# A change to a kernel

A Trainium2 kernel in raw Bass. Each change is traced through the code before it is run; then its result is given, and at the end why.

## The inputs

From the reference program:

~~~python
D_MODEL = 1024
BATCH = 1
SEQ = 512
DEPTH = 1
NSA_HEADS = 8
NSA_KV_GROUPS = 2
NSA_HPG = NSA_HEADS // NSA_KV_GROUPS
NSA_HEAD_DIM = 64
CMP_BLOCK = 32
CMP_STRIDE = 16
CMP_HIDDEN = 256
SLC_BLOCK = 64
SLC_COUNT = 16
WINDOW = 512
Q_BLOCK = 128
ROPE_THETA = 500000.0
ROPE_DIM = NSA_HEAD_DIM // 4
RET_HEADS = 4
RET_HEAD_DIM = 128
RET_CHUNK = 128
RET_ROT_BASE = 10000.0
MLP_HIDDEN = 4 * D_MODEL
NORM_EPS = 1e-6
NEG = -1e30
BIG = 1e30
NSA_Q_W = NSA_HEADS * NSA_HEAD_DIM
NSA_KV_W = NSA_KV_GROUPS * NSA_HEAD_DIM
RET_W = RET_HEADS * RET_HEAD_DIM
IN_SIZES = (NSA_Q_W, NSA_KV_W, NSA_KV_W, NSA_KV_W, NSA_KV_W, NSA_KV_W, NSA_KV_W, 3 * NSA_HEADS,
            RET_W, RET_W, RET_W, RET_W, D_MODEL, D_MODEL)
IN_WIDTH = sum(IN_SIZES)
CHUNK = 64
HEAD_DIM = 64
FOX_HEADS = 8
DSA_HEADS = 8
IDX_HEADS = 8
IDX_DIM = 32
TOPK_MAX = 256
ROPE_FRACTION = 4
D_FF = 2816
N_SUBLAYERS = 3
FOX_WIDTH = FOX_HEADS * HEAD_DIM
DSA_WIDTH = DSA_HEADS * HEAD_DIM
D_IN = sum(IN_SIZES_2)
def setup_inputs(seed=0):
    out = dict(first_inputs(seed))
    for name, value in second_inputs(seed + 1).items():
        if name != "x":
            out[name + "_2"] = value
    return out
def setup_inputs(seed=0):
    import zlib
    import numpy as np
    out = dict(_drawn_inputs(seed))
    spreads = {}
    factors = {'norm_mix': 3.777,
     'cmp_pos_k': 8.0,
     'cmp_pos_v': 3.876,
     'norm_mlp': 3.072,
     'norm_final': 2.802,
     'ada_b_2': 3.493,
     'norm_g_2': 4.241,
     'fox_f_bias_2': 64.0,
     'fox_qk_g_2': 8.0,
     'dsa_qk_g_2': 8.0}
    for name, (base, spread) in spreads.items():
        noise = np.random.default_rng([zlib.crc32(name.encode()), seed]).standard_normal(out[name].shape)
        drawn = base * np.exp(spread * noise) if base else spread * noise
        out[name] = jnp.asarray(drawn.astype(out[name].dtype))
    for name, factor in factors.items():
        out[name] = (out[name] * factor).astype(out[name].dtype)
    return out
~~~

## The kernel

This version passes the check below. Parts that the changes do not touch are left out, as marked.

~~~python
import math
from contextlib import ExitStack
import numpy as np
import concourse.bass as bass
from concourse import mybir
F32 = mybir.dt.float32
F32R = mybir.dt.float32r
I32 = mybir.dt.int32
ALU = mybir.AluOpType
ACT = mybir.ActivationFunctionType
AX = mybir.AxisListType.X
P = 128
S = 512
NT = S // P
D = 1024
KD = D // P
SLAB = 1024
SLOTS = 4
ADA_SLOTS = 6
EPS = 1e-6
NEG = -1e30
TAKEN = -2e30
MAGIC = 12582912.0
TOPK = min(256, S // 4)
# ... lines 25 to 27 left out
MLP_H = 4096
FFN_H = 2816
N_CMP = (S - 32) // 16 + 1
CMP_S = 16
C_ID, C_MEAN, C_HD128, C_HD64, C_PN, C_PR, C_PI, C_CAUSAL, C_ADM, C_CMP, C_MISC = [i * P for i in range(11)]
C_AV = C_MISC
C_INV = C_MISC + NT
C_EPS = C_INV + 4
C_END = C_EPS + 1
V_MIX, V_MLP, V_FINAL, V_G2, V_C, V_ADAB = 0, 8, 16, 24, 48, 56
V2_PEK, V2_PEV, V2_FQ, V2_FK, V2_DQ, V2_DK, V2_N = 0, 16, 32, 33, 34, 35, 36
def weight_stream():
    at, n = {}, 0
    for name, count in (("nsa", 10), ("rq", 4), ("cmpk", 4), ("rk", 4), ("cmpv", 4), ("rvg", 8), ("mix1", 24), ("out1", 8),
                        ("up0", 16), ("down0", 16), ("up1", 16), ("down1", 16),
                        ("f1up0", 24), ("f1down0", 12), ("f1up1", 20), ("f1down1", 10),
                        ("fox", 8), ("dsa", 11), ("mix2", 24), ("out2", 8),
                        ("f2up0", 24), ("f2down0", 12), ("f2up1", 20), ("f2down1", 10)):
        at[name] = n
        n += count
    return at, n
AT, N_SLABS = weight_stream()
def proj_blocks():
    rope = lambda t, i, trig, perm, scale=1.0: ("rope", t, i, trig, perm, scale)
    nsa = [("B", W1["q"] + 128 * b, 256, True, [rope("qT", 2 * b + c, 0, C_PN, 0.125) for c in range(2)]) for b in range(2)]
# ... lines 53 to 88 left out
def mix_kernel(nc, T, out):
    with ExitStack() as ctx:
        def sem(name):
            return ctx.enter_context(nc.semaphore(name))
        base = 16512
        used = [base]
        def sb(name, shape, dt=F32, at=None):
            size = int(np.prod(shape[1:])) * 4
            if at is None:
                at = used[0]
                used[0] += (size + 31) // 32 * 32
                assert used[0] <= 229344, used[0]
            return nc.alloc_sbuf_tensor_at(name, list(shape), dt, offset=at)
        KB = 1024
# ... lines 103 to 108 left out
        R = used[0]
# ... lines 110 to 117 left out
        rqT, rkT, qT, srg, kvT, rv = (t4(n, a) for n, a in (("rqT", 0), ("rkT", 8), ("qT", 16), ("srg", 24),
                                                         ("kvT", 32), ("rv", 44)))
        vrow = sb("vrow", [P, NT, 256], F32, R + 40 * KB)
        dmat = t4("dmat", 52)
        gates = sb("gates", [P, NT, 24], F32, R + 60 * KB)
        kcmpT = sb("kcmpT", [P, 32], F32, R + 61 * KB)
        vcmp = sb("vcmp", [32, P], F32, R + 61 * KB + 128)
# ... lines 125 to 140 left out
        FT = sb("FT", [8, S], F32, R + 44 * KB)
# ... lines 142 to 144 left out
        cst = sb("cst", [P, C_END])
# ... lines 146 to 159 left out
        PT = sb("PT", [P, 2, S])
        SQ = [Pb[:, 0, :], Pb[:, 1, :], PT[:, 0, :], PT[:, 1, :]]
# ... lines 162 to 165 left out
        SQUARES = [st[:, 0, :], st[:, 1, :], st[:, 2, :], st[:, 3, :], tmp[:, 2, :], tmp[:, 3, :], st[:, 0, :], st[:, 1, :]]
# ... lines 167 to 175 left out
        PB4 = [Pb[:, 0, :], Pb[:, 1, :], st[:, 2, :], st[:, 3, :]]
        PT4 = [PT[:, 0, :], PT[:, 1, :], st[:, 0, :], st[:, 1, :]]
        BUF = dict(rqT=rqT, rkT=rkT, qT=qT, srg=srg, kvT=kvT, rv=rv, vrow=vrow, fqT=fqT, fkT=fkT, dqT=dqT, fv=fv,
                   iqT=iqT, ikT=ikT, dkT=dkT)
        ps = ctx.enter_context(nc.psum_tensor("ps", [P, 8, S], F32))
        col = lambda c, n=1: cst[:, c:c + n]
        ident = cst[:, C_ID:C_ID + P]
        def ada_slot(u):
            n = u % ADA_SLOTS
            return adaw[:, n, :] if n < 4 else trig[:, n - 4, :, :].rearrange("p a n -> p (a n)")
        def modsum(b):
            return tmp[:, 2 * (b % 2):2 * (b % 2) + 2, :].rearrange("p a n -> p (a n)")
# ... lines 188 to 223 left out
        BL = dict(zip(("nsa", "rq", "rk", "rvg", "fox", "dsa"), proj_blocks()))
        PLAN = {name: plan_projection(b) for name, b in BL.items()}
# ... lines 226 to 234 left out
        PEND = dict(zip(BL, [*list(P0.values())[1:], p]))
        GEND = dict(zip(BL, [*list(G0.values())[1:], g]))
        post_event, last_event = {}, {}
        for name in BL:
            p = P0[name]
            for turn in PLAN[name][1]:
                for kind, v in turn:
                    post_event[name, kind, v] = p
                    last_event[name, v] = p
                    p += 1
        SLOT_FREE = {}
        slot_event = {}
        for name in BL:
            for v in range(len(PLAN[name][0])):
                SLOT_FREE[name, v] = slot_event.get(v % 4, -1) + 1
                slot_event[v % 4] = last_event[name, v]
        MS_EVENT = {}
        n_ms = {}
        for name in BL:
            for turn in PLAN[name][1]:
                for kind, v in turn:
                    if kind == "ms":
                        n_ms[name, v] = len(MS_EVENT)
                        MS_EVENT[len(MS_EVENT)] = post_event[name, kind, v]
        post_ms = lambda name, v: n_ms[name, v]
        N_ROW_DMAS = 13
        OUT_DONE = {}
        mm = 0
        for name, blocks in BL.items():
            g, s = G0[name], AT[name]
            for b in blocks:
                s += {"A": 2, "B": 2, "K": 1, "G": 0}[b[0]]
                for x in range(n_out[b[0]]):
                    if b[0] != "G" and x == {"A": 3, "B": 1, "K": 3}[b[0]]:
                        OUT_DONE[g] = (w_used, s)
                    else:
                        mm += 1
                        OUT_DONE[g] = (pj_mm, mm)
                    g += 1
        DOWN_DONE = {}
        X_BEFORE_NORM = [0, 8, 24, 32, 48, 56]
        X_BEFORE_DOWN = dict(out1=8, down0=16, down1=24, f1down0=40, f1down1=48, out2=56, f2down0=64, f2down1=72)
        H_NORM = {0: 0, 1: 1, 3: 2, 4: 3, 5: 4}
        GAIN = {0: vec[:, V_MIX:V_MIX + 8], 1: vec[:, V_MLP:V_MLP + 8], 2: vec[:, V_FINAL:V_FINAL + 8],
                3: geff[:, 0:8], 4: geff[:, 8:16], 5: geff[:, 16:24]}
        SHIFT = {3: mod[:, 0:8], 4: mod[:, 24:32], 5: mod[:, 48:56]}
        QKG = {0: V2_FQ, 1: V2_FK, 2: V2_DQ, 3: V2_DK}
        DOWN_K = dict(down0=16, down1=16, f1down0=12, f1down1=10, f2down0=12, f2down1=10, out1=8, out2=8)
        for d, name in enumerate(X_BEFORE_DOWN):
            for m in range(KD):
                DOWN_DONE[name, m] = (dn_done, 7 * d + m + 1) if m < KD - 1 else (w_used, AT[name] + DOWN_K[name])
        def gate_done(b, n, br, c):
            return (mx_g, 8 * b + 2 * n + br + 1) if c == 0 else (w_used, AT[("mix1", "mix2")[b]] + 6 * n + 3 * br + 2)
        def branch_done(b, n, br, c):
            return (mx_p, 8 * b + 2 * n + br + 1) if c == 0 else (w_used, AT[("mix1", "mix2")[b]] + 6 * n + 3 * br + 3)
        def nsa_steps():
            out_ = []
            for c in range(4):
                for g in range(2):
                    for i in range(NT):
                        rows_ = slice(64 * g, 64 * g + 64)
                        head = 4 * g + c
                        q = qT[rows_, c, i * P:(i + 1) * P]
                        for b, (k, v) in enumerate((
                                (kcmpT[rows_, 0:N_CMP], [vcmp[0:N_CMP, 64 * g:64 * g + 64]]),
                                (kvT[rows_, 2, 0:(i + 1) * P], [vrow[:, j, 64 * g:64 * g + 64] for j in range(i + 1)]),
                                (kvT[rows_, 3, 0:(i + 1) * P],
                                 [vrow[:, j, 128 + 64 * g:192 + 64 * g] for j in range(i + 1)]))):
                            out_.append(dict(q=q, k=k, v=v, n=k.shape[-1], i=i, c=c, half=g, mask="cmp" if b == 0 else "causal",
                                             gate=gates[:, i, 3 * head + b:3 * head + b + 1], first=b == 0, last=b == 2,
                                             av=col(C_AV + i) if b == 0 else None))
            return out_
        def fox_steps():
            return [dict(q=fqT[64 * g:64 * g + 64, c, i * P:(i + 1) * P], k=fkT[64 * g:64 * g + 64, c, 0:(i + 1) * P],
                         v=[fv[:, j, 64 * (2 * c + g):64 * (2 * c + g) + 64] for j in range(i + 1)], n=(i + 1) * P, i=i, c=c,
                         half=g, mask="fox", head=2 * c + g, gate=None, av=None, first=True, last=True)
                    for c in range(4) for g in range(2) for i in range(NT)]
        def dsa_steps():
            return [dict(q=dqT[64 * g:64 * g + 64, c, i * P:(i + 1) * P], k=dkT[64 * g:64 * g + 64, 0, 0:(i + 1) * P],
                         v=[dvrow[:, j, :] for j in range(i + 1)], n=(i + 1) * P, i=i, c=c, half=g, mask="dsa",
                         gate=None, av=None, first=True, last=True)
                    for c in range(4) for g in range(2) for i in reversed(range(NT))]
        def fox_dsa_steps():
            return fox_steps() + [{**t, "c": t["c"] + 4} for t in dsa_steps()]
        STEPS = {"nsa": nsa_steps(), "fd": fox_dsa_steps()}
        N_SELECT = 2 + 2 * (TOPK // 8)
        SELECT_AT = [(12, 21), (22, 28), (28, 34)]
        at_qk, at_max, at_exp, at_rcp, at_nrm, at_tr, at_pt, at_pv, at_hi, at_done = (
            {ph: sem(f"{ph}_{w}") for ph in STEPS} for w in ("qk", "max", "exp", "rcp", "nrm", "tr", "pt", "pv", "hi", "done"))
        N_CH = {"nsa": 4, "fd": 8}
        OUT = {"nsa": [[O1["a"][k][:, c, :] for c in range(4)] for k in range(2)],
               "fd": [[O2["ab"[c // 4]][k][:, c % 4, :] for c in range(8)] for k in range(2)]}
        CHUNK_END = {ph: [max(s for s, t in enumerate(steps) if t["c"] == c) for c in range(N_CH[ph])]
                     for ph, steps in STEPS.items()}
        LAG = dict(max=1, exp=2, rcp=3, diag=4, turn=5, copy=6, values=7, out_hi=8, out_lo=9)
        ROUNDS = {ph: len(steps) + LAG["values"] for ph, steps in STEPS.items()}
        MOD_STEP = {11 * b + 14: b for b in range(9)}
        UNITS = [(i, (h,)) for i in (3, 2) for h in range(8)] + [(1, (h, h + 4)) for h in range(4)]
        UNIT_AT = {4 * (u // 3) + u % 3: u for u in range(len(UNITS))}
        SUMS = [0]
        for i, hs in UNITS:
            SUMS.append(SUMS[-1] + len(hs))
        ONES = col(C_AV + 1)
        def by_group(t, slot, c):
            return t[:, slot, :].rearrange("p (k g c d) -> p c k g d", k=4, g=2, c=2)[:, c]
        def by_head(t, slot, c):
            return t[:, slot, :].rearrange("p (k c g d) -> p c k g d", k=4, g=2, c=2)[:, c]
        block = ctx.enter_context(nc.Block())
        @block.sync
        def _(sp):
            def load(s, src, after=None):
                slot = AT_SLOT(s)
                if after is not None:
                    sp.wait_ge(w_split, after)
                if len(src.shape) == 4:
                    for g in range(2):
                        dst = raw[:, slot, :].rearrange("p (k g n) -> p k g n", k=src.shape[1], g=2)[:, :, g, :]
                        sp.dma_start(dst, src[:, :, g, :]).then_inc(w_landed[slot], 16)
                    return
                for a in (0, 64):
                    dst = raw[a:a + 64, slot, :]
                    if len(src.shape) == 3:
                        dst = dst.rearrange("p (k n) -> p k n", k=src.shape[1])
                    sp.dma_start(dst, src[a:a + 64]).then_inc(w_landed[slot], 16)
            def AT_SLOT(s):
                return s % SLOTS
            def load_next(s, src):
                load(s, src, s - SLOTS + 1 if s >= SLOTS else None)
            def cols(w, k0, c0, stride):
                v = w[k0 * P:(k0 + 4) * P, :].rearrange("(k p) n -> p k n", p=P)
                if stride == P:
                    return v[:, :, c0:c0 + 256]
                return v[:, :, c0:c0 + 2 * stride].rearrange("p k (g n) -> p k g n", n=stride)[:, :, :, 0:P]
            def load_projection(name, w, start=0, end=N_SLABS):
                s = AT[name]
                for b in BL[name]:
                    if b[0] in "AB":
                        for q in range(2):
                            if start <= s - AT[name] < end:
                                load_next(s, cols(w, 4 * q, b[1], b[2]))
                            s += 1
                    elif b[0] == "K":
                        load_next(s, w.rearrange("(k p) n -> p k n", p=P)[:, :, b[1]:b[1] + P])
                        s += 1
            def load_mix(name, w, ga, gb, wa, wb, heads_apart, start, end):
                s = AT[name]
                for n in range(4):
                    for gate, wp, apart in ((ga, wa, heads_apart), (gb, wb, False)):
                        for q in range(2):
                            if start <= s - AT[name] < end:
# ... lines 385 to 398 left out
            def load_rows(name, w, k0):
                s0 = AT[name]
                K = DOWN_K[name]
# ... lines 402 to 412 left out
            def load_up(name, c0, ws):
# ... lines 414 to 419 left out
                with sp.Fori(0, n) as i:
                    for j, (w, q, b) in enumerate(body):
                        sp.wait_ge(w_split, i * 4 + (s0 + j - SLOTS + 1))
                        v = w[4 * q * P:4 * (q + 1) * P, :].rearrange("(k p) n -> p k n", p=P)
# ... lines 424 to 427 left out
            w_in, w_in_2 = T["w_in"][0], T["w_in_2"][0]
            load_projection("nsa", w_in)
            def load_cmp(name, w):
                v = w.rearrange("(s p) n -> p s n", p=P)
                for q in range(4):
                    load_next(AT[name] + q, v[:, 4 * q:4 * q + 4, :])
# ... lines 434 to 437 left out
            load_projection("rvg", w_in)
            mix1 = ("mix1", w_in, W1["ga"], W1["gb"], T["w_proj_a"][0], T["w_proj_b"][0], True)
            load_mix(*mix1, 0, SLOTS)
            ada = T["ada_w_2"][0]
# ... lines 442 to 455 left out
            def load_ffn(f, w1, w3, w2):
                for h in range(2):
                    load_up(f"{f}up{h}", 1536 * h, [w1, w3])
                    load_rows(f"{f}down{h}", w2, 12 * h)
# ... lines 460 to 470 left out
        def _(pool):
            def low(s, i=None):
                slot = s % SLOTS
                pool.wait_ge(w_hi, s + 1 if i is None else i * SLOTS + (s + 1))
                parts = [(wlo[:, slot, :], raw[:, slot, :], whi[:, slot, :])]
                if i is None and s < 4:
                    parts = [(by_head(wlo, slot, c), by_group(raw, slot, c), by_head(whi, slot, c)) for c in range(2)]
                for lo, src, hi in parts:
                    last = pool.tensor_tensor(lo, src, hi.bitcast(F32), ALU.subtract)
                last.then_inc(w_split, 1)
            def lows(start, end):
                with pool.Fori(0, (end - start) // SLOTS) as i:
                    for j in range(SLOTS):
                        low(start + j, i)
                for s in range(end - (end - start) % SLOTS, end):
                    low(s)
            def retention():
                for h in range(4):
                    r, o = PT[:, h % 2, :], st[:, h % 2, :]
                    pool.wait_ge(rt_rcp, h + 1)
                    pool.tensor_tensor(o, o, r, ALU.mult).then_inc(rt_m, 1)
                    pool.wait_ge(rt_m, h + 1)
                    pool.wait_ge(pj_silu, h + 1)
                    pool.tensor_tensor(o, o, srg[:, h, :], ALU.mult).then_inc(rt_o, 1)
                    pool.wait_ge(rt_hi, h + 1)
                    pool.tensor_tensor(O1["b"][1][:, h, :], o, O1["b"][0][:, h, :].bitcast(F32), ALU.subtract)\
                      .then_inc(rt_done, 1)
            def modulation():
                for b in range(9):
                    for k in range(1, KD):
                        pool.wait_ge(mod_prod, KD * b + k + 1)
                        if k >= 2:
                            pool.wait_ge(mod_added, (KD - 1) * b + k - 1)
                        pool.tensor_tensor(modsum(b), modsum(b), ada_slot(KD * b + k), ALU.add).then_inc(mod_added, 1)
# ... lines 505 to 511 left out
        def _(pe):
            after_compress = {"rk": 1, "rvg": 2}
            def three(out_, lhi, llo, rhi, rlo, first, last):
                pe.matmul(out_, lhi, rhi, start=first, stop=False)
                pe.matmul(out_, lhi, rlo, start=False, stop=False)
                return pe.matmul(out_, llo, rhi, start=False, stop=last)
            def slab(s, k=4):
                return (whi[:, s % SLOTS, :].rearrange("p (k n) -> p k n", k=k),
                        wlo[:, s % SLOTS, :].rearrange("p (k n) -> p k n", k=k))
            def turn_vectors():
                pe.wait_ge(ld_rows, 16 * N_ROW_DMAS)
                pe.wait_ge(x_ready, 4)
                pe.transpose(ps[:, 2, 0:P], rows[:, 0:P], ident).then_inc(vec_turned, 1)
                pe.transpose(ps[:, 3, 0:V2_N], rows[0:V2_N, P:2 * P], cst[0:V2_N, C_ID:C_ID + V2_N]).then_inc(vec_turned, 1)
            def norm(n):
                for m in range(3):
# ... lines 528 to 542 left out
            def projection(name, hn):
# ... lines 544 to 548 left out
                def bank(x):
                    if x >= 4:
                        pe.wait_ge(pj_ev, x - 3)
                    if name in after_compress and x < G0[name] + 4 and x % 4 == 0:
                        pe.wait_ge(cm_hid, after_compress[name])
                    return x % 4
                for n in range(len(blocks) + 2):
                    if n < len(blocks):
# ... lines 557 to 608 left out
                        else:
# ... lines 610 to 623 left out
                            for rowsrc in (dkrow, ikrow):
# ... lines 625 to 627 left out
                                mm.then_inc(pj_mm, 1)
                                out_of.append(g)
                                g += 1
                    for kind, v in turns[n]:
# ... lines 632 to 634 left out
                        if kind == "ms":
                            pe.wait_ge(pj_ev, out_of[v] + 1)
                            m = post_ms(name, v)
                            pe.matmul(ps[:, 4 + p % 4, :], cst[:, C_HD64:C_HD64 + P], SQ[m % 4], start=True, stop=True)\
                              .then_inc(pj_post, 1)
                        else:
# ... lines 641 to 644 left out
                            perm = c[4] if c[0] == "rope" else c[5]
                            pe.matmul(ps[:, 4 + p % 4, :], cst[:, perm:perm + P], st[:, v % 4, :], start=True, stop=True)\
                              .then_inc(pj_post, 1)
                        p += 1
            def retention():
                def pv(x):
                    h, j = x // NT, x % NT
                    pe.wait_ge(rt_sd, x + 1)
                    if j == 0 and h >= 2:
                        pe.wait_ge(rt_ev, h - 1)
                    pe.matmul(ps[:, 3 + h % 2, j * P:S], rv[:, j, h * P:h * P + P], tmp[:, x % 4, 0:S - j * P],
                              start=j == 0, stop=j == NT - 1).then_inc(rt_pv, 1)
                def head_sum(h):
                    pe.wait_ge(rt_ev, h + 1)
                    pe.matmul(ps[:, 5 + h % 2, :], cst[:, C_HD128:C_HD128 + P], PT[:, h % 2, :], start=True, stop=True)\
                      .then_inc(rt_sum, 1)
                pe.wait_ge(pj_dve, PEND["rvg"])
                pe.wait_ge(pj_ev, GEND["rvg"])
                for x in range(16 + 3):
                    if x < 16:
# ... lines 665 to 667 left out
                        pe.matmul(ps[:, x % 3, 0:S - j * P], rkT[:, h, j * P:j * P + P], rqT[:, h, j * P:S],
                                  start=True, stop=True).then_inc(rt_qk, 1)
                    if 2 <= x < 18:
                        pv(x - 2)
# ... lines 672 to 686 left out
            def compress_out():
# ... lines 688 to 690 left out
                for kv in range(2):
                    for hc in range(2):
                        at = (2 * kv + hc) * 64
                        mm = pe.transpose(ps[:, 7, at:at + 62], hidrow[0:62, kv, P * hc:P * hc + P], cst[0:62, C_ID:C_ID + 62])
                mm.then_inc(cm_turn, 1)
                pe.wait_ge(cm_hidT, 1)
                for kv in range(2):
                    for g in range(2):
                        gs = slice(64 * g, 64 * g + 64)
                        for hc in range(2):
                            hid = hidc[:, kv, hc, N_CMP * g:N_CMP * (g + 1)]
                            if kv == 0:
                                mm = pe.matmul(ps[gs, 7, 0:N_CMP], cmpw2[:, 0, hc, :], hid, start=hc == 0, stop=hc == 1)
                            else:
                                mm = pe.matmul(ps[0:N_CMP, 7, 128 + 64 * g:192 + 64 * g], hid, cmpw2[:, 1, hc, :],
                                               start=hc == 0, stop=hc == 1)
                mm.then_inc(cm_out, 1)
            def modulation_sums(b):
                pe.wait_ge(mod_added, (KD - 1) * (b + 1))
                for m in range(KD):
                    mm = pe.matmul(ps[:, 7, KD * b + m:KD * b + m + 1], modsum(b)[:, m * P:(m + 1) * P], ONES,
                                   start=True, stop=True)
                mm.then_inc(mod_summed, 1)
            def index_unit(u):
                i, heads = UNITS[u]
                if u >= 1:
                    pe.wait_ge(ix_relu, u)
                pe.wait_ge(fk_ready, u // 3 + 1)
                for a, h in enumerate(heads):
                    rs, n = slice(32 * (h % 4), 32 * (h % 4) + 32), (i + 1) * P
                    mm = pe.matmul(ps[:, 7, a * n:a * n + n], iqT[rs, h // 4, i * P:(i + 1) * P], ikT[rs, 0, 0:n],
                                   start=True, stop=True)
                mm.then_inc(ix_mm, 1)
            def attention(ph):
                steps = STEPS[ph]
                def scores(s):
                    t = steps[s]
                    n, i = t["n"], t["i"]
                    if s >= 3:
                        pe.wait_ge(at_exp[ph], s - 2)
                    mask = {"causal": (i * P, C_CAUSAL, P), "fox": (i * P, C_CAUSAL, P), "cmp": (0, C_CMP + 32 * i, n),
                            "dsa": None}[t["mask"]]
                    mm = pe.matmul(ps[:, s % 3, 0:n], t["q"], t["k"], start=True, stop=mask is None)
                    if mask is not None:
                        at, c, w = mask
                        mm = pe.matmul(ps[:, s % 3, at:at + w], ident, cst[:, c:c + w], start=False, stop=True)
                    mm.then_inc(at_qk[ph], 1)
                def forget_keys(h):
                    if h >= 1:
                        pe.wait_ge(fk_ready, h)
                        pe.wait_ge(ix_relu, min(3 * h, len(UNITS)))
                    pe.matmul(ps[:, 7, :], cst[0:8, C_ID + h:C_ID + h + 1].broadcast_to([8, P]), FT[:, :],
                              start=True, stop=True).then_inc(fk_mm, 1)
                def turn(s):
                    t = steps[s]
                    pe.wait_ge(at_nrm[ph], s + 1)
                    if s >= 2:
                        pe.wait_ge(at_pt[ph], s - 1)
                    for j in range(len(t["v"])):
                        nk = min(P, t["n"] - j * P)
                        mm = pe.matmul(ps[0:nk, 3 + s % 2, j * P:j * P + P], PB4[s % 4][:, j * P:j * P + nk], diag[:, s % 2, :],
                                       start=True, stop=True)
                    mm.then_inc(at_tr[ph], 1)
                def values(s):
                    t = steps[s]
                    pe.wait_ge(at_pt[ph], s + 1)
                    if t["c"] >= 2 and s == CHUNK_END[ph][t["c"] - 1] + 1:
                        pe.wait_ge(at_done[ph], t["c"] - 1)
                    nv = len(t["v"])
                    for j in range(nv):
                        nk = min(P, t["n"] - j * P)
                        mm = pe.matmul(ps[64 * t["half"]:64 * t["half"] + 64, 5 + t["c"] % 2, t["i"] * P:(t["i"] + 1) * P],
                                       t["v"][j], PT4[s % 4][0:nk, j * P:j * P + P], start=t["first"] and j == 0,
                                       stop=t["last"] and j == nv - 1)
                    mm.then_inc(at_pv[ph], 1)
                n = len(steps)
                if ph == "fd":
                    forget_keys(0)
                for r in range(ROUNDS[ph]):
                    if r < n:
                        scores(r)
                    if 0 <= r - LAG["turn"] < n:
                        turn(r - LAG["turn"])
                    if 0 <= r - LAG["values"] < n:
                        values(r - LAG["values"])
                    if ph == "nsa" and r in MOD_STEP:
                        modulation_sums(MOD_STEP[r])
                    if ph == "fd" and r in UNIT_AT:
                        index_unit(UNIT_AT[r])
                    if ph == "fd" and r % NT == NT - 1 and r < 7 * NT:
                        forget_keys(r // NT + 1)
            def forget_back():
                pe.wait_ge(pj_ev, GEND["dsa"])
                pe.wait_ge(pj_dve, PEND["dsa"])
                pe.wait_ge(f_scan, 1)
                for t in range(NT):
                    mm = pe.transpose(ps[:, 6, 8 * t:8 * t + 8], FT[:, t * P:t * P + P], cst[0:8, C_ID:C_ID + 8])
                mm.then_inc(f_back, 1)
                pe.wait_ge(f_ready, 1)
            def mix(b, name, outs):
                s = AT[name]
                for n in range(4):
                    for br in range(2):
                        x0 = 16 * b + 4 * n + 2 * br
                        for c in range(2):
                            if n >= 1:
                                pe.wait_ge(mx_sig, x0 + c - 4 + 1)
                        for q in range(2):
                            pe.wait_ge(w_split, s + 1)
                            hi, lo = slab(s)
                            for c in range(2):
                                for k in range(4):
                                    kk = 4 * q + k
                                    mm = three(ps[:, 4 * br + c, :], hi[:, k, P * c:P * c + P], lo[:, k, P * c:P * c + P],
                                               hhi[:, kk, :], hlo[:, kk, :], kk == 0, kk == 7)
                                if q == 1 and c == 0:
                                    mm.then_inc(mx_g, 1)
                            mm.then_inc(w_used, 1)
                            s += 1
                        pe.wait_ge(w_split, s + 1)
                        hi, lo = slab(s)
                        ohi, olo = outs["ab"[br]]
# ... lines 813 to 912 left out
            def ffn(f, hn):
                for h in range(2):
                    name = f"f{f + 1}down{h}"
                    ffn_up(f, h, hn)
                    u1 = 22 * f + 12 * h + (12 if h == 0 else 10)
                    def free(m):
                        if m < 4:
                            pe.wait_ge((ff_m1, ff_m2)[m // 2], u1)
                        elif h == 1:
                            pe.wait_ge(x_ready, X_BEFORE_DOWN[f"f{f + 1}down0"] + m + 1)
                    down(name, hidhi, hidlo, ff_ready, 22 * f + 12 * h, free)
# ... lines 924 to 944 left out
            attention("nsa")
            pe.wait_ge(at_done["nsa"], 4)
            pe.wait_ge(mod_ready, 1)
            mix(0, "mix1", O1)
# ... lines 949 to 963 left out
            attention("fd")
            pe.wait_ge(at_done["fd"], 8)
            mix(1, "mix2", O2)
            down("out2", mixhi, mixlo, mx_ready, 8,
# ... lines 968 to 978 left out
        def _(sc):
# ... lines 980 to 995 left out
            def highs_of_rows(name, late=0):
                K, s0 = DOWN_K[name], AT[name] + SLOTS
                n4 = (K - late) // 4
                with sc.Fori(0, n4) as i:
                    for j in range(4):
                        high(s0 + j, i)
                for k in range(4 * n4, K - late):
                    high(s0 + k)
# ... lines 1004 to 1102 left out
            def retention_high(h):
                sc.wait_ge(rt_o, h + 1)
                sc.activation(O1["b"][0][:, h, :], st[:, h % 2, :], ACT.Copy).then_inc(rt_hi, 1)
            def retention():
                for h in range(4):
                    sc.wait_ge(rt_pv, 4 * h + 4)
                    if h >= 2:
                        sc.wait_ge(rt_done, h - 1)
                    sc.activation(st[:, h % 2, :], ps[:, 3 + h % 2, :], ACT.Copy)
                    sc.activation(PT[:, h % 2, :], ps[:, 3 + h % 2, :], ACT.Square).then_inc(rt_ev, 1)
                    sc.wait_ge(rt_sum, h + 1)
                    sc.activation(PT[:, h % 2, :], ps[:, 5 + h % 2, :], ACT.Sqrt, bias=col(C_EPS)).then_inc(rt_root, 1)
                    if h >= 1:
                        retention_high(h - 1)
            def shift_dmas(kv):
                for g in range(2):
                    src = kvT[64 * g:64 * g + 64, kv, :]
                    sc.dma_start(kshift[0:64, g, :], src).then_inc(cm_shift, 16)
                    sc.dma_start(kshift[64:128, g, 0:S - 1], src[:, 1:S]).then_inc(cm_shift, 16)
            def attention(ph):
                steps = STEPS[ph]
                ohi = OUT[ph][0]
                def outputs(c):
                    sc.wait_ge(at_pv[ph], CHUNK_END[ph][c] + 1)
                    sc.activation(ohi[c], ps[:, 5 + c % 2, :], ACT.Copy).then_inc(at_hi[ph], 1)
                def forget_keys(h):
                    sc.wait_ge(fk_mm, h + 1)
                    if h >= 2:
                        sc.wait_ge(at_max[ph], NT * (h - 1))
                    sc.activation(fkb[:, h % 2, :], ps[:, 7, :], ACT.Copy).then_inc(fk_ready, 1)
                def diagonal(s):
                    sc.wait_ge(at_rcp[ph], s + 1)
                    if s >= 2:
                        sc.wait_ge(at_tr[ph], s - 1)
                    sc.activation(diag[:, s % 2, :], ident, ACT.Copy, scale=stat[:, s % 8, 2:3]).then_inc(at_nrm[ph], 1)
                def copy_turned(s):
                    sc.wait_ge(at_tr[ph], s + 1)
                    if s >= 4:
                        sc.wait_ge(at_pv[ph], s - 3)
                    t = steps[s]
                    nk, w = min(P, t["n"]), len(t["v"]) * P
                    sc.activation(PT4[s % 4][0:nk, 0:w], ps[0:nk, 3 + s % 2, 0:w], ACT.Copy).then_inc(at_pt[ph], 1)
                def exponentials(s):
                    t = steps[s]
                    sc.wait_ge(at_max[ph], s + 1)
                    if s >= 4:
                        sc.wait_ge(at_tr[ph], s - 3)
                    src = Sp[:, s % 2, 0:t["n"]] if t["mask"] in ("fox", "dsa") else ps[:, s % 3, 0:t["n"]]
                    sc.activation(PB4[s % 4][:, 0:t["n"]], src, ACT.Exp, bias=stat[:, s % 8, 0:1],
                                  accum_out=stat[:, s % 8, 1:2]).then_inc(at_exp[ph], 1)
                def index_relu(u):
                    i, heads = UNITS[u]
                    n = (i + 1) * P * len(heads)
                    sc.wait_ge(ix_mm, u + 1)
                    if u >= 2:
                        sc.wait_ge(ix_acc, SUMS[u - 1])
                    sc.activation(tmp[:, 2 + u % 2, 0:n], ps[:, 7, 0:n], ACT.Relu, scale=32 ** -0.5).then_inc(ix_relu, 1)
# ... lines 1160 to 1176 left out
            def forget():
                z, e = score[0:8, 0, :], score[0:8, 1, :]
                sc.wait_ge(pj_ev, GEND["fox"])
                sc.activation(z, narrowT[0:8, :], ACT.Identity, bias=foxb[:, 0:1]).then_inc(f_z, 1)
                sc.wait_ge(f_e, 1)
                sc.activation(e, e, ACT.Exp, scale=-1.0).then_inc(f_l, 1)
                sc.wait_ge(f_e, 2)
                sc.activation(e, e, ACT.Ln).then_inc(f_l, 1)
            def forget_back():
                sc.wait_ge(f_back, 1)
                sc.activation(Fq[:, :, :], ps[:, 6, 0:32].rearrange("p (t h) -> p t h", t=NT), ACT.Copy).then_inc(f_ready, 1)
# ... lines 1188 to 1244 left out
            def small_weights(count, parts):
                for lo, src in parts:
                    sc.dma_start(wsm[:, :, lo:lo + src.shape[2]], src).then_inc(ld_wsm, 16)
            sc.dma_start(cst[:, :], T["consts"]).then_inc(ld_cst, 16)
            for half in range(2):
                cols = slice(half * D // 2, (half + 1) * D // 2)
                sc.dma_start(xrow[:, :, cols], T["x"][0].rearrange("(t p) d -> p t d", p=P)[:, :, cols])\
                  .then_inc(ld_x[half], 16)
            vectors = [(V_MIX, T["norm_mix"][0]), (V_MLP, T["norm_mlp"][0]), (V_FINAL, T["norm_final"]),
                       (V_G2, T["norm_g_2"][0].rearrange("s d -> (s d)")), (V_C, T["c_2"][0]), (V_ADAB, T["ada_b_2"][0])]
# ... lines 1255 to 1259 left out
            for at, v in ((V2_FQ, T["fox_qk_g_2"][0]), (V2_DQ, T["dsa_qk_g_2"][0])):
                for half in range(2):
                    sc.dma_start(rows[at:at + 2, P + 64 * half:P + 64 * half + 64], v).then_inc(ld_rows, 16)
            sc.dma_start(foxb[:, :], T["fox_f_bias_2"][0].rearrange("(h a) -> h a", a=1)).then_inc(ld_rows, 16)
            sc.dma_start(posi[:, :], T["positions"].broadcast_to([P, S])).then_inc(ld_pos, 16)
# ... lines 1265 to 1272 left out
            def sines(table):
                for f in range(2):
                    sc.wait_ge(trig_arg, 4 * table[1] + 2 * table[0] + f + 1)
                    sc.activation(trig[:, table[0], f, :], trig[:, table[0], f, :], ACT.Sin).then_inc(trig_ready, 1)
            def compress_sigmoids(kv):
                name = ("cmpk", "cmpv")[kv]
                for q in range(4):
                    high(AT[name] + SLOTS + q)
                sc.wait_ge(w_used, AT[name] + 4)
                sc.activation(hidrow[0:62, kv, :], ps[0:62, 0, 0:256], ACT.Sigmoid).then_inc(cm_sig, 1)
            projection("nsa", {2: lambda: [sines((tb, 0)) for tb in range(2)]})
            sc.wait_ge(pj_dve, PEND["nsa"])
            sc.wait_ge(pj_ev, GEND["nsa"])
            shift_dmas(0)
            projection("rq")
# ... lines 1288 to 1298 left out
            win2 = T["w_in_2"][0].rearrange("(k p) n -> p k n", p=P)
            sc.wait_ge(pj_ev, GEND["nsa"])
            with nc.allow_non_contiguous_dma(reason="48 narrow columns"):
                small_weights(2, [(0, win2[:, :, W2["ff"]:W2["ff"] + 8]), (8, win2[:, :, W2["ik"]:W2["ik"] + 40])])
# ... lines 1303 to 1334 left out
        def _(v_):
            ve = v_
            chain = [0]
            def link(ins):
                chain[0] += 1
                ins.then_inc(dve, 1)
                ve.wait_ge(dve, chain[0])
            def norm(n):
                a, b, q = tmp[:, 0, :], tmp[:, 1, :], SQUARES
                for x, (out_, in0, in1, square, add) in enumerate(((a, q[2], q[3], 4, 0), (b, q[4], q[5], 6, 0),
                                                                   (a, a, q[6], 7, 1), (b, b, q[7], 8, 2), (a, a, b, 8, 4))):
                    ve.wait_ge(n_sq, 8 * n + square)
                    if add:
                        ve.wait_ge(n_add, 5 * n + add)
                    ve.tensor_tensor(out_, in0, in1, ALU.add).then_inc(n_add, 1)
                ve.wait_ge(n_root, n + 1)
                link(ve.reciprocal(root[:, n, :], root[:, n, :]))
# ... lines 1352 to 1361 left out
                def low(m):
                    ve.wait_ge(n_hi, h8 + m + 1)
                    hi_ = hhi[:, m, :].bitcast(F32)
                    if n in SHIFT:
                        i_ = ve.scalar_tensor_tensor(out=hlo[:, m, :], in0=st[:, 2 + m % 2, :], scalar=SHIFT[n][:, m:m + 1],
                                                     in1=hi_, op0=ALU.add, op1=ALU.subtract)
                    else:
                        i_ = ve.tensor_tensor(hlo[:, m, :], st[:, 2 + m % 2, :], hi_, ALU.subtract)
                    i_.then_inc(h_ready, 1)
# ... lines 1371 to 1440 left out
                def finish(h):
                    ve.wait_ge(rt_root, h + 1)
                    ve.reciprocal(PT[:, h % 2, :], PT[:, h % 2, :]).then_inc(rt_rcp, 1)
# ... lines 1444 to 1471 left out
            def compress_hidden(kv):
                ve.wait_ge(cm_sig, kv + 1)
                ve.tensor_tensor(hidrow[0:62, kv, :], ps[0:62, 0, 0:256], hidrow[0:62, kv, :], ALU.mult).then_inc(cm_hid, 1)
            def compress_out():
                ve.wait_ge(cm_turn, 1)
                ve.tensor_copy(hidc[:, :, :, :].rearrange("p v c n -> p (v c n)").rearrange("p (a n) -> p a n", a=4)[:, :, 0:62],
                               ps[:, 7, 0:256].rearrange("p (a n) -> p a n", a=4)[:, :, 0:62]).then_inc(cm_hidT, 1)
                ve.wait_ge(cm_out, 1)
                ve.tensor_copy(kcmpT[:, 0:N_CMP], ps[:, 7, 0:N_CMP]).then_inc(cm_done, 1)
                ve.tensor_copy(vcmp[0:N_CMP, :], ps[0:N_CMP, 7, P:2 * P]).then_inc(cm_done, 1)
            def attention(ph):
                steps = STEPS[ph]
                ohi, olo = OUT[ph]
                def maxima(s):
                    t = steps[s]
                    n, i = t["n"], t["i"]
                    sp_, o = Sp[:, s % 2, 0:n], ps[:, s % 3, 0:n]
                    ve.wait_ge(at_qk[ph], s + 1)
                    if ph == "fd" and s >= 2:
                        ve.wait_ge(at_exp[ph], s - 1)
                    if t["mask"] == "fox":
                        h = t["head"]
# ... lines 1494 to 1501 left out
                    ve.tensor_reduce(stat[:, s % 8, 0:1], sp_ if ph == "fd" else o, AX, ALU.max,
                                     negate=True).then_inc(at_max[ph], 1)
                def reciprocals(s):
                    t = steps[s]
                    q = stat[:, s % 8, 2:3]
                    ve.wait_ge(at_exp[ph], s + 1)
                    ins = ve.reciprocal(q, stat[:, s % 8, 1:2])
                    if ph == "fd":
# ... lines 1510 to 1514 left out
                    if s >= 2:
                        ve.wait_ge(at_tr[ph], s - 1)
                    ve.tensor_scalar(diag[:, s % 2, :], ident, q, t["gate"], ALU.mult, ALU.mult).then_inc(at_nrm[ph], 1)
                def outputs(c):
                    if ph == "nsa" and c == 0:
                        ve.wait_ge(rt_done, 4)
                    ve.wait_ge(at_hi[ph], c + 1)
                    ve.tensor_tensor(olo[c], ps[:, 5 + c % 2, :], ohi[c].bitcast(F32), ALU.subtract)\
                      .then_inc(at_done[ph], 1)
                def modulation_product(u):
                    b, k = u // KD, u % KD
                    ve.wait_ge(ada_landed[u % ADA_SLOTS], 16 * (u // ADA_SLOTS) + 16)
                    if k == 0 and b >= 2:
                        ve.wait_ge(mod_summed, b - 1)
                    w = ada_slot(u)
                    ve.tensor_scalar(modsum(b) if k == 0 else w, w, vec[:, V_C + k:V_C + k + 1], None, ALU.mult)\
                      .then_inc(mod_prod, 1)
# ... lines 1532 to 1558 left out
            def forget():
                z, e, mn = score[0:8, 0, :], score[0:8, 1, :], sel[0:8, 3, :]
                ve.wait_ge(f_z, 1)
                ve.scalar_tensor_tensor(out=e, in0=z, scalar=-1.0, in1=z, op0=ALU.mult, op1=ALU.max).then_inc(f_e, 1)
                ve.tensor_scalar(mn, z, 0.0, None, ALU.min)
                ve.wait_ge(f_l, 1)
                ve.tensor_scalar(e, e, 1.0, None, ALU.add).then_inc(f_e, 1)
                ve.wait_ge(f_l, 2)
                ve.tensor_tensor_scan(FT[:, :], mn, e, 0.0, ALU.add, ALU.subtract).then_inc(f_scan, 1)
            def index_prepare():
                link(ve.tensor_copy(sel[:, 0, 0:P], cst[:, C_ADM:C_ADM + P]))
                link(ve.tensor_scalar(rowS[:, :, 40:48], rowS[:, :, 40:48], 8 ** -0.5, None, ALU.mult))
            def score_of(i):
                return sel[:, 0, P:3 * P] if i == 1 else score[:, i % 2, 0:(i + 1) * P]
# ... lines 1573 to 1585 left out
            def select_ops():
                ops = []
                for n_done, i in enumerate((3, 2, 1)):
                    w = score_of(i)
                    dg = w[:, i * P:(i + 1) * P]
                    def admissible(dg=dg, n_done=n_done):
                        ve.wait_ge(ix_acc, 8 * (n_done + 1))
                        link(ve.tensor_tensor(dg, dg, cst[:, C_ADM:C_ADM + P], ALU.add))
                    def largest(w=w):
                        link(ve.max(top8[:, :], w))
                    def take(w=w):
                        link(ve.match_replace(w, top8[:, :], w, TAKEN))
                    def mask(w=w, i=i):
                        ve.tensor_scalar(sel[:, i, 0:(i + 1) * P], w, (NEG + TAKEN) / 2, NEG, ALU.is_gt, ALU.mult)\
                          .then_inc(ix_done, 1)
# ... lines 1601 to 1620 left out
            def down(name, scale=None):
                for m in range(KD):
                    ve.wait_ge(*DOWN_DONE[name, m])
                    if scale is None:
                        ve.tensor_tensor(xT[:, m, :], xT[:, m, :], ps[:, m, :], ALU.add).then_inc(x_ready, 1)
                    else:
                        ve.scalar_tensor_tensor(out=xT[:, m, :], in0=ps[:, m, :], scalar=scale[:, m:m + 1], in1=xT[:, m, :],
                                                op0=ALU.mult, op1=ALU.add).then_inc(x_ready, 1)
            def up(h):
                def chunks(i):
                    for c in range(4):
                        at = i * 4 + (16 * h + c + 1)
                        ve.wait_ge(up_relu, at)
                        if not isinstance(i, int):
                            ve.wait_ge(up_ready, i * 4 + (16 * h + c - 3))
                        ve.tensor_tensor(tmp[:, c, :], st[:, c, :], st[:, c, :], ALU.mult).then_inc(up_t, 1)
                        ve.wait_ge(up_hi, at)
                        pick = lambda t: t[:, c, :] if isinstance(i, int) else t[:, bass.ds(i * 4 + c, 1), :].rearrange(
                            "p k n -> p (k n)")
                        ve.tensor_tensor(pick(hidlo), tmp[:, c, :], pick(hidhi).bitcast(F32), ALU.subtract)\
                          .then_inc(up_ready, 1)
# ... lines 1642 to 1669 left out
            def ffn(f, scale):
                for h in range(2):
                    ffn_up(f, h)
                    down(f"f{f + 1}down{h}", scale)
            def split_small(b):
                ve.wait_ge(ld_wsm, 16 if b == 0 else 48)
                n = 24 if b == 0 else 48
                ve.tensor_copy(wsmhi[:, :, 0:n], wsm[:, :, 0:n]).then_inc(wsm_hi, 1)
                ve.wait_ge(wsm_hi, b + 1)
                ve.tensor_tensor(wsmlo[:, :, 0:n], wsm[:, :, 0:n], wsmhi[:, :, 0:n].bitcast(F32), ALU.subtract)\
                  .then_inc(wsm_ready, 1)
# ... lines 1681 to 1739 left out
    for at, width, rot in ((C_PN, 64, 16), (C_PR, 128, 128), (C_PI, 32, 8)):
        half = rot // 2
# ... lines 1742 to 1755 left out
    def inverse(base, rot):
        return np.exp(f32(-math.log(base)) * np.arange(rot // 2, dtype=f32) * f32(2.0) / f32(rot))
    def inverse2(rot):
        return (500000.0 ** (-np.arange(0, rot, 2, dtype=f32) / f32(rot)).astype(np.float64)).astype(f32)
    for n, (inv, width) in enumerate(((inverse(500000.0, 16), 64), (inverse(10000.0, 128), 128), (inverse2(16), 64),
                                      (inverse2(8), 32))):
        half = len(inv)
# ... lines 1763 to 1767 left out
def decay_table():
    g = 1.0 - 2.0 ** (-5.0 - np.arange(4))
    rel = np.arange(S)[None, :] - np.arange(P)[:, None]
    t = np.where(rel[:, None, :] >= 0, g[None, :, None] ** np.maximum(rel, 0)[:, None, :], 0.0)
    return np.ascontiguousarray(t.reshape(P, 4 * S).astype(np.float32))
_NAMES = ["x", "positions", "norm_mix", "w_in", "cmp_pos_k", "cmp_pos_v", "cmp_k_w1", "cmp_k_w2", "cmp_v_w1", "cmp_v_w2",
# ... lines 1774 to 1776 left out
def kernel(**inputs):
# ... lines 1778 to 1783 left out
    tensors = {name: nc.dram_tensor(f"in_{name}", a.shape, mybir.dt.from_np(a.dtype), kind="ExternalInput").ap()
               for name, a in arrays.items()}
    out = nc.dram_tensor("out_y", (1, S, D), F32, kind="ExternalOutput").ap()
# ... lines 1787 to 1790 left out
~~~

## The check

Each version is built for the chip and then run in the instruction-level simulator with its race detector on. The run must end, and the outputs must be finite and agree with the reference within bounds. A version can fail by a data race, a semaphore race, a deadlock, NaN or inf, wrong values, a read of memory that it has not written, or a refusal by the build. The simulator fills memory that was never written with NaN and refuses most reads of bytes that still belong to an earlier tile.

## Change 1, to the kernel above

~~~diff
--- before.py
+++ after.py
@@ -290,17 +290,17 @@
         def nsa_steps():
             out_ = []
             for c in range(4):
-                for g in range(2):
-                    for i in range(NT):
-                        rows_ = slice(64 * g, 64 * g + 64)
-                        head = 4 * g + c
-                        q = qT[rows_, c, i * P:(i + 1) * P]
-                        for b, (k, v) in enumerate((
-                                (kcmpT[rows_, 0:N_CMP], [vcmp[0:N_CMP, 64 * g:64 * g + 64]]),
-                                (kvT[rows_, 2, 0:(i + 1) * P], [vrow[:, j, 64 * g:64 * g + 64] for j in range(i + 1)]),
-                                (kvT[rows_, 3, 0:(i + 1) * P],
-                                 [vrow[:, j, 128 + 64 * g:192 + 64 * g] for j in range(i + 1)]))):
-                            out_.append(dict(q=q, k=k, v=v, n=k.shape[-1], i=i, c=c, half=g, mask="cmp" if b == 0 else "causal",
+                for i in range(NT):
+                    for b in range(3):
+                        for g in range(2):
+                            rows_ = slice(64 * g, 64 * g + 64)
+                            head = 4 * g + c
+                            n = i + 1
+                            k, v = ((kcmpT[rows_, 0:N_CMP], [vcmp[0:N_CMP, 64 * g:64 * g + 64]]),
+                                    (kvT[rows_, 2, 0:n * P], [vrow[:, j, 64 * g:64 * g + 64] for j in range(n)]),
+                                    (kvT[rows_, 3, 0:n * P], [vrow[:, j, 128 + 64 * g:192 + 64 * g] for j in range(n)]))[b]
+                            out_.append(dict(q=qT[rows_, c, i * P:n * P], k=k, v=v, n=k.shape[-1], i=i, c=c, half=g,
+                                             mask="cmp" if b == 0 else "causal",
                                              gate=gates[:, i, 3 * head + b:3 * head + b + 1], first=b == 0, last=b == 2,
                                              av=col(C_AV + i) if b == 0 else None))
             return out_
@@ -763,7 +763,46 @@
                                        t["v"][j], PT4[s % 4][0:nk, j * P:j * P + P], start=t["first"] and j == 0,
                                        stop=t["last"] and j == nv - 1)
                     mm.then_inc(at_pv[ph], 1)
+                def score_pair(s):
+                    masked = []
+                    for x in (s, s + 1):
+                        t = steps[x]
+                        if x >= 3:
+                            pe.wait_ge(at_exp[ph], x - 2)
+                        pe.matmul(ps[:, x % 3, 0:t["n"]], t["q"], t["k"], start=True, stop=False)
+                        at, c, w = (0, C_CMP + 32 * t["i"], t["n"]) if t["mask"] == "cmp" else (t["i"] * P, C_CAUSAL, P)
+                        masked.append((ps[:, x % 3, at:at + w], cst[:, c:c + w]))
+                    for o, m in masked:
+                        pe.matmul(o, ident, m, start=False, stop=True).then_inc(at_qk[ph], 1)
+                def value_pair(s):
+                    pe.wait_ge(at_pt[ph], s + 2)
+                    t = steps[s]
+                    if t["c"] >= 2 and s == CHUNK_END[ph][t["c"] - 1] + 1:
+                        pe.wait_ge(at_done[ph], t["c"] - 1)
+                    nv = len(t["v"])
+                    for j in range(nv):
+                        nk = min(P, t["n"] - j * P)
+                        for x in (s, s + 1):
+                            u = steps[x]
+                            mm = pe.matmul(ps[64 * u["half"]:64 * u["half"] + 64, 5 + u["c"] % 2, u["i"] * P:(u["i"] + 1) * P],
+                                           u["v"][j], PT4[x % 4][0:nk, j * P:j * P + P], start=u["first"] and j == 0,
+                                           stop=u["last"] and j == nv - 1)
+                            if j == nv - 1:
+                                mm.then_inc(at_pv[ph], 1)
                 n = len(steps)
+                if ph == "nsa":
+                    for p in range(n // 2 + 4):
+                        if p < n // 2:
+                            score_pair(2 * p)
+                        if 0 <= p - 2 < n // 2:
+                            turn(2 * p - 4)
+                            turn(2 * p - 3)
+                        if 0 <= p - 3 < n // 2:
+                            value_pair(2 * p - 6)
+                        for r in (2 * p, 2 * p + 1):
+                            if r in MOD_STEP:
+                                modulation_sums(MOD_STEP[r])
+                    return
                 if ph == "fd":
                     forget_keys(0)
                 for r in range(ROUNDS[ph]):
~~~

### Trace

1. Hunks in order.
- `nsa_steps`: the nest changes from c, g, i, b to c, i, b, g. It changes the order of 96 dicts over `qT`, `kcmpT`, `kvT`, `vcmp`, `vrow` and `gates`.
- `score_pair`: PE only. It writes banks x%3, waits on `at_exp` and increments `at_qk`.
- `value_pair`: PE only. It reads `PT4`, writes bank 5+c%2, waits on `at_pt` and `at_done`, and increments `at_pv`.
- New nsa loop of 52 trips: it calls `turn` (banks 3 and 4) and `modulation_sums` (bank 7), then returns. The fd path is unchanged.

2. Are the dicts the same set? `head = 4 * g + c`, `n = i + 1`, and the slices `i * P:n * P` and `0:n * P` equal the old ones. The tuple indexed by `[b]` holds the same three key and value pairs. Gate column 3*head+b, `first`, `last` and `av` agree. There are 4·4·3·2 = 96 steps. Steps 2m and 2m+1 share c, i and b and have half 0 and half 1, so both members of a pair have equal n, mask and nv. This justifies the shared `nv` and `nk`.

3. Does `CHUNK_END` still hold? c stays outermost, so the ends are 23, 47, 71 and 95. The test `s == CHUNK_END[ph][t["c"] - 1] + 1` sits on s = 48 and 72, both even, so the first member of a pair meets it. At s = 48, `at_done` ≥ 1 means chunk 0 has been read out of bank 5; at 72, ≥ 2 frees bank 6. Chunks end on odd steps, so no pair straddles two.

4. Does reordering break accumulation in the value banks? For a given (c, i, g) the steps are b = 0, 1, 2, separated by the other half's steps. `start` is set only at b = 0, j = 0. The Trainium skill's page on PSUM says this clears bits over the bank times the 32-partition quadrants written. Half 0 writes partitions 0-63 and half 1 writes 64-127, so the quadrants are disjoint and neither start clears the other's bits. Within one half, the start for tile i+1 comes only after b = 2 of tile i, and cleared bits leave data. Interleaving j across the two halves is safe for the same reason.

5. Could two row tiles collide in a bank? The score operands have rows 0-63 and then 64-127, so these are different row tiles. They write x%3 and (x+1)%3: banks 0,1; 2,0; 1,2. These are always different. The mask matmuls have K = 128. In `value_pair` both matmuls contract from partition 0 (128 rows, or 31 for cmp), so they share their row start and differ in column half. Operand bases match: q and k share `rows_`, and v and `PT4` start at 0.

6. Does the split between score and mask upset its group? The score has `stop=False` and the mask has `start=False, stop=True` in the same bank; between them only the other bank is touched. `at_qk` rises on the mask for s, then on the one for s+1, and PE matmuls complete in program order. So `at_qk` ≥ s+1 still means step s is complete.

7. Bank reuse for scores: step x waits on `at_exp` ≥ x-2, so exp(x-3) has read the bank; exp itself waited for the max. At p = 1, x = 2 has no wait and x = 3 waits for 1. At p = 24, x = 48 and 49 wait for 46 and 47. The last, x = 95, waits for 93.

8. Buffers after that. `turn(s)` still waits `at_nrm` ≥ s+1 and `at_pt` ≥ s-1, so banks 3+s%2 have been copied before reuse. `copy_turned` waits `at_pv` ≥ s-3 before writing `PT4[s % 4]`. `value_pair` increments `at_pv` on each member's own last matmul, s first, so that count means the same. It waits `at_pt` ≥ s+2, which covers both members. `PB4` is held by `at_tr` ≥ s-3, and `diag` by `at_tr` ≥ s-1.

9. Deadlock is the serious suspicion: PE takes two steps at a time while ACT and DVE walk rounds with `LAG`. Trip p first issues scores 2p and 2p+1, needing exp(2p-2).
- exp(2p-2) waits `at_tr` ≥ 2p-5, that is `turn(2p-6)`, issued on trip p-1. Its max needs score 2p-2, also trip p-1.
- Work the other queues hold before it: DVE's reciprocal up to 2p-4 needs `at_tr` ≥ 2p-5, available. ACT's copy up to 2p-6 needs `turn(2p-6)` and `at_pv` ≥ 2p-9; trip p-1 issued values through 2p-7.

10. Then `turn(2p-4)` and `turn(2p-3)`. The second needs `at_nrm` ≥ 2p-2, the reciprocal of 2p-3, which needs exp(2p-3) and `at_tr` ≥ 2p-4, that is `turn(2p-5)` from trip p-1. It also needs `at_pt` ≥ 2p-4, copy(2p-5): that copy needs `turn(2p-5)` and `at_pv` ≥ 2p-8, both issued. exp(2p-1), which may precede that copy on ACT, needs score 2p-1 and `turn(2p-5)`: both issued. `value_pair(2p-6)` needs copy(2p-5), just shown free. Thus no wait reaches ahead in PE's queue.

11. First trips with numbers. p = 0: scores 0, 1. p = 1: scores 2, 3. p = 2: scores 4, 5 need exp 1, 2; turns 0, 1 need norms 0, 1. p = 3: scores 6, 7, turns 2, 3 (turn 3 needs copy 1), values 0, 1. Last: p = 49 turns 94, 95; p = 50 values 94, 95.

12. Chunk outputs: `outputs(c)` on ACT at lag 8 needs `at_pv` 24, 48 and so on; at round 2p its step is 2p-8, already issued by trip p-1. DVE's lag 9 is later still. At p = 27 PE waits `at_done` ≥ 1 for chunk 0, whose values ended at p = 14, long before.

13. Modulation: `MOD_STEP` keys are 14, 25, ..., 102. Trips cover r = 0..103, so r = 102 is met on p = 51 and all nine sums run. At each r PE has issued at least what the old loop had: r = 25 is on p = 12, after scores to 25, turns to 21 (old 20), values to 19 (old 18). The extra work needs other engines at most around round r+1. `modulation_product` waits `mod_summed` ≥ b-1 only from b = 2, that is on the sum for block b-2. Its exact placement on DVE is left out, as are parts of `maxima` and `reciprocals`; nothing printed makes the margin close.

14. Takeover from retention: scores 0-2 went without an `at_exp` wait before too, and the first turn waits on norms that follow ACT work queued after retention's reads of banks 3 to 6. `value_pair(0)` follows `at_pt` from the same queue. Names: `n` in `attention` is assigned before the nsa loop, and `return` skips only the fd part. `ROUNDS["nsa"]` remains for the other engines, with 96 steps.

15. Forecast: no fault found. The riskiest access is the interleaved accumulation of both halves in one bank, closed by the slice `64 * u["half"]:64 * u["half"] + 64`, which keeps the halves in separate quadrants. The next risk is the doubled PE step, closed by steps 9 and 10. The residual doubt is the unseen DVE placement of modulation work. The version should pass.

Verdict before the run: it passes the check (chance of passing: 88 in 100).

### Result

The version passed the check. It also gave the right result on a Trainium2 chip.

## Why change 1 passed

A near version deadlocked:

~~~text
DeadlockException: Deadlock detected!
simulate(): machine quiescent with 15 timeline(s) still parked — deadlock:
  The program has branches, so an instruction said to be still to come may never run.
  Core 0: DVE is stuck at I-14422 (TensorTensor, kernel.py:1743): mod_summed (Sem132) is 8 and must be >= 9. Everything found on this core that adds to it has run; PE I-3795 (Matmult, kernel.py:7
~~~

From that version to this one:

~~~diff
--- before.py
+++ after.py
@@ -792,5 +792,5 @@
                 n = len(steps)
                 if ph == "nsa":
-                    for p in range(n // 2 + 3):
+                    for p in range(n // 2 + 4):
                         if p < n // 2:
                             score_pair(2 * p)
@@ -798,5 +798,5 @@
                             turn(2 * p - 4)
                             turn(2 * p - 3)
-                        if 0 <= p - 3:
+                        if 0 <= p - 3 < n // 2:
                             value_pair(2 * p - 6)
                         for r in (2 * p, 2 * p + 1):
~~~

The easiest place to break is the tail of the new loop. Scores, turns and values all finish by p = 50, where `value_pair(2 * p - 6)` takes steps 94 and 95. `MOD_STEP = {11 * b + 14: b for b in range(9)}` still puts block 8 at r = 102. The old loop reached it because `ROUNDS["nsa"]` is 96 + 7 = 103.

The near version looped over `range(n // 2 + 3)`, 51 trips, so r stopped at 101 and `modulation_sums(8)` was never emitted. Its message reports this: DVE waits for `mod_summed` 9 and finds 8, everything found that adds to it having run. The waiting line itself is left out.

With `range(n // 2 + 4)` there are 52 trips; p = 51 covers r = 102 and 103. That extra trip needs the second edit: under `if 0 <= p - 3:` p = 51 would call `value_pair(96)`, past the 96 steps (not run). `0 <= p - 3 < n // 2` stops it.

The rule comes from the code and the message: an emission loop must reach every key of the side work it carries. The interleaved value groups hold by a skill-page rule: `first_mm` clears per bank × quadrant, and the two halves write partitions 0-63 and 64-127.

The trace in hindsight. Step 13 decided it: it counts r = 0..103, places r = 102 on p = 51 and finds all nine sums, exactly what the near version lost. Step 11 ends the value pairs at p = 50 but does not test the guard at p = 51. Step 13 left the DVE placement of the modulation work open, and step 14 took the handover from retention partly from unprinted order. The simulator pass settles both for its own run; the right result on the chip is separate evidence for the chip.

To carry over. When a per-step emission loop is regrouped into pairs, recount the last trip against every side task keyed to the old round number (here `MOD_STEP`'s 102), and check that each stage's guard stops it on the added trips.
